# A change to a kernel

A Trainium2 kernel in raw Bass. Each change is traced through the code before it is run; then its result is given, and at the end why.

## The inputs

From the reference program:

~~~python
D_MODEL = 1024
BATCH = 1
SEQ = 512
DEPTH = 1
MEM_LEN = 256
ROPE_THETA = 500000.0
EPS = 1e-6
NEG = -1e30
Q_BLOCK = 128
N_BRANCH = 3
BRANCH_WIDTH = 512
A_HEADS = 8
A_HEAD_DIM = 64
A_ROT = A_HEAD_DIM // 4
IDX_HEADS = 8
IDX_DIM = 64
IDX_ROT = IDX_DIM // 4
TOPK_MAX = 256
B_HEADS = 8
B_NOPE = 64
B_ROPE = 32
B_VDIM = 64
B_QK = B_NOPE + B_ROPE
B_Q_RANK = 384
B_KV_RANK = 256
M_HEADS = 4
M_HEAD_DIM = 128
SPLITS = (
    A_HEADS * A_HEAD_DIM,
    A_HEADS * A_HEAD_DIM,
    A_HEADS * A_HEAD_DIM,
    IDX_HEADS * IDX_DIM,
    IDX_DIM,
    IDX_HEADS,
    BRANCH_WIDTH,
    B_Q_RANK,
    B_KV_RANK,
    B_ROPE,
    BRANCH_WIDTH,
    M_HEADS * M_HEAD_DIM,
    BRANCH_WIDTH,
    N_BRANCH * D_MODEL,
)
D_IN = (4 * A_HEADS * A_HEAD_DIM + IDX_DIM + IDX_HEADS + BRANCH_WIDTH
        + B_Q_RANK + B_KV_RANK + B_ROPE + BRANCH_WIDTH
        + M_HEADS * M_HEAD_DIM + BRANCH_WIDTH + N_BRANCH * D_MODEL)
POOL_WINDOWS = (2, 4, 8, 16)
N_HEADS = 16
def setup_inputs(seed=0):
    out = dict(first_inputs(seed))
    for name, value in second_inputs(seed + 1).items():
        if name != "x":
            out[name + "_2"] = value
    return out
def setup_inputs(seed=0):
    import zlib
    import numpy as np
    out = dict(_drawn_inputs(seed))
    spreads = {}
    factors = {'g_norm': 8.0,
     'g_qn_a': 8.0,
     'g_kn_a': 8.0,
     'g_cq': 8.0,
     'g_ckv': 8.0,
     'g_qn_b': 8.0,
     'g_kn_b': 8.0,
     'g_mem': 8.0,
     'g_qn_m': 8.0,
     'g_kn_m': 8.0,
     'pe_k_2': 64.0,
     'pe_v_2': 30.28,
     'norm_mix_2': 8.0,
     'w_in_2': 5.917,
     'w_pool_2': 6.052,
     'pool_scale_2': 8.0,
     'w_ck1_2': 8.0,
     'w_ck2_2': 8.0,
     'w_cv1_2': 8.0,
     'w_cv2_2': 8.0,
     'w_proj_pool_2': 6.054,
     'w_proj_nsa_2': 8.0,
     'w_out_2': 5.795,
     'norm_mlp_2': 64.0,
     'w_ff1_2': 8.0,
     'w_ff2_2': 8.0}
    for name, (base, spread) in spreads.items():
        noise = np.random.default_rng([zlib.crc32(name.encode()), seed]).standard_normal(out[name].shape)
        drawn = base * np.exp(spread * noise) if base else spread * noise
        out[name] = __import__('jax').numpy.asarray(drawn.astype(out[name].dtype))
    for name, factor in factors.items():
        out[name] = (out[name] * factor).astype(out[name].dtype)
    return out
~~~

## The kernel

This version passes the check below. Parts that the changes do not touch are left out, as marked.

~~~python
from contextlib import ExitStack
import itertools
import numpy as np
import concourse.bass as bass
from concourse import mybir
ALU = mybir.AluOpType
ACT = mybir.ActivationFunctionType
AX = mybir.AxisListType
F32 = mybir.dt.float32
F32R = mybir.dt.float32r
I32 = mybir.dt.int32
P = 128
S = 512
# ... lines 14 to 24 left out
QA, KA, VA, QI, KI, WI, ZA, CQ, CKV, KR, ZB, QM, ZM, GATES = (
# ... lines 26 to 31 left out
W1C = 2352
POOLC, WPOOLC = 3376, 3648
GATED2 = 512
# ... lines 35 to 49 stand in the diff
RING = 4
IN1_AT, IN1_COL, MEM_AT = (0, 1, 2, 3, 4, 5, 8, 9, 10, 11), (3, 4, 0, 1, 2, 5, 6, 7, 8, 9), (6, 7)
# ... lines 52 to 54 left out
STRIPS = ("A" * 12 + "D" + "AAAA" + "D" + "DD" + "DDDD" * 2 + "DD" + "A" * 6 + "D" * 8 + "DD"
# ... lines 56 to 107 left out
    return sum(who in g for g in GROUP_OF[:through + 1])
# ... lines 109 to 117 left out
def wait(eng, sem, value):
    if not isinstance(value, int) or value > 0:
        eng.wait_ge(sem, value)
def constants():
# ... lines 122 to 129 left out
    pos = (np.arange(TT)[None, :] * P + p[:, None]).astype(np.float64)
# ... lines 131 to 141 left out
    first, rest, halo = (np.zeros((P, 4, n)) for n in (P, P, 16))
# ... lines 143 to 154 left out
def two_block_kernel(
# ... lines 156 to 159 left out
    with ExitStack() as ctx:
# ... lines 161 to 164 left out
        def place(name, shape, dt=F32, where=None):
# ... lines 166 to 171 left out
        proj = place("proj", [P, TT, GATES])
# ... lines 173 to 258 left out
        ident = col["ident"]
# ... lines 260 to 265 left out
        rows = {}
        v_c = place("v_c", [P, TT, P])
        for name, src, w in (("qb", g_qn_b[0:1, 64:96], 0), ("kb", g_kn_b[0:1, 64:96], 32),
                             ("qa", g_qn_a[0:1, 0:16], 64), ("ka", g_kn_a[0:1, 0:16], 80)):
# ... lines 270 to 315 left out
        bank = [ctx.enter_context(nc.psum_tensor(f"bank{i}", [P, 512], F32)) for i in range(8)]
# ... lines 317 to 333 left out
        sem = {n: ctx.enter_context(nc.semaphore(n)) for n in names}
        landed_lo = [ctx.enter_context(nc.semaphore(f"landed_lo{i}")) for i in range(RING)]
        landed = [ctx.enter_context(nc.semaphore(f"landed{i}")) for i in range(RING)]
        UNITS, PASSES = [], []
        STAGE_UNITS, STAGE_PASSES = {}, {}
        def add_pass(stage, units, **empty):
            STAGE_UNITS.setdefault(stage, [len(UNITS), 0])
            STAGE_PASSES.setdefault(stage, [len(PASSES), 0])
            for j, u in enumerate(units):
                UNITS.append(dict(dict(start=True, stop=True, gate=None, k_lo=None), **u,
                                  pas=len(PASSES), first=j == 0, last=j == len(units) - 1))
            PASSES.append(dict(last=len(UNITS) - 1, **empty))
            STAGE_UNITS[stage][1] = len(UNITS)
            STAGE_PASSES[stage][1] = len(PASSES)
# ... lines 348 to 353 stand in the diff
            o = 0 if i == 1 else 256 if i == 2 else 640
# ... lines 355 to 357 left out
        def unit(h, i, width=64, **rest):
            return dict(rows=half_rows(h) if width == 64 else slice(0, P), cols=slice(i * P, (i + 1) * P), **rest)
# ... lines 360 to 365 left out
        for pair in range(HEADS // 2):
            add_pass("b", [
                unit(h, i, q=q_t[0:96, h % 4, i * P:(i + 1) * P], k=k_t[0:96, h % 4, 0:(i + 1) * P],
                     mask=causal_mask(i), n=(i + 1) * P, scale=96 ** -0.5,
# ... lines 370 to 372 left out
        for h in range(4):
            add_pass("b", [unit(h, i, width=P, q=q_t[:, h, i * P:(i + 1) * P], k=k_t[:, h, 0:256],
                                mask=causal[:, 0:256], n=256, scale=P ** -0.5,
                                v=[kvm[:, t, 512 + P * h:512 + P * h + P] for t in range(2)]) for i in range(TT)],
                     z=proj[:, h, ZM:ZM + S], y=proj[:, h, ZM:ZM + S])
        def nsa_unit(g, pair, i, kind, odd):
            h = 2 * pair + odd
            u = dict(q=queries2[g][h][:, i * P:(i + 1) * P], scale=64 ** -0.5, stop=kind == 2,
                     start=pair % 2 == 0 and i == LARGE_SMALL[0] and kind == 1,
                     gate=gsig[:, i, 24 * g + 3 * h + kind:24 * g + 3 * h + kind + 1])
            vc = (VS2, VW2)[kind - 1] + 64 * g
            k_hi, k_lo = (part[:, 0:max(i + 1, 2) * P] for part in keys2[g][kind - 1])
            u.update(k=k_hi, k_lo=k_lo, n=(i + 1) * P, mask=causal_mask(i),
                     v=[proj[:, t, vc:vc + 64] for t in range(i + 1)])
            return unit(h, i, **u)
# ... lines 388 to 395 stand in the diff
                more = [proj[:, t, QA:QA + S] for t in range(4)]
            elif stage == "n":
                more = [proj[:, t, W1C:W1C + S] for t in range(4)]
            else:
                flat_sc = sc[:].rearrange("p a b -> p (a b)")
                small = [allow[:, 256 * k:256 * k + 256] for k in range(4)]
                return ([flat_sc[:, S * k:S * k + S] for k in range(2)] + small[0:2]
                        + [flat_sc[:, 1024 + 384 * k:1408 + 384 * k] for k in range(2)] + small[2:4])
            return [sc[:, k, :] for k in range(4)] + more
        def prob_slots(stage):
            if stage == "a":
# ... lines 407 to 424 stand in the diff
        def entry(stage, pos):
            order = ORDER[stage]
            return order[pos] if 0 <= pos < len(order) else None
# ... lines 428 to 437 stand in the diff
        def turn_of(e):
            k = TURNS.index(e)
            return k, k - 4 if e[0] == "m" else int(e[1])
        def key_turns(e):
            return sum(t in KEY_TURNS for t in TURNS[:TURNS.index(e) + 1])
# ... lines 443 to 449 stand in the diff
        block = ctx.enter_context(nc.Block())
# ... lines 451 to 453 left out
        def _(sp):
# ... lines 455 to 462 left out
                    sp.wait_ge(sem["pair_used"], p - (RING - 1))
# ... lines 464 to 484 left out
            for src in (norm_mix_2[0].rearrange("(r c) -> r c", c=P), norm_mlp_2[0].rearrange("(r c) -> r c", c=P),
# ... lines 486 to 488 left out
                sp.dma_start(vec_b[r:r + src.shape[0], :], src).then_inc(sem["vec_in"], 16)
                r += src.shape[0]
            sp.wait_ge(sem["half_set"], 1)
            for r, c, src in ((0, 0, g_qn_b[0:1, 0:64]), (1, 0, g_kn_b[0:1, 0:64]),
# ... lines 493 to 495 left out
                sp.dma_start(vec_b[r:r + 1, c:c + src.shape[1]], src).then_inc(sem["gains_in"], 16)
            sp.dma_start(proj[:, 0:2, 2792:2792 + D], mem[0].rearrange("(t p) d -> p t d", p=P)).then_inc(sem["mem_in"], 16)
            for dst, src in rows.values():
                sp.dma_start(dst[:], src.to_broadcast(dst.shape)).then_inc(sem["row_in"], 16)
# ... lines 500 to 545 left out
                        sp.wait_ge(sem["pair_used"], p - (RING - 1))
# ... lines 547 to 580 left out
            sp.wait_ge(sem["applied"], len(UNITS))
# ... lines 582 to 590 left out
            def ff2_quarters(f):
                b11, b12, b21, b22 = (0, "b11", 0, 0), (1, "b12", 0, 1), (2, "b21", 1, 0), (3, "b22", 1, 1)
                for n, name, q, s in (b11, b12, b22, b21) if isinstance(f, int) else (b11, b12, b21, b22):
                    if not isinstance(f, int):
                        sp.wait_ge(sem["product_done"], f * 7 + (PRODUCTS.index(RAW_FREE[name]) - 6))
# ... lines 596 to 615 left out
        def _(pool):
# ... lines 617 to 625 left out
            def split(p, slot, halves, width, first=0):
                pool.wait_ge(sem["hi_made"], splits_through(p, first))
                pool.tensor_tensor(w_lo[:, slot, 0:halves, 0:width], raw[:, slot, 0:halves, 0:width],
                                   w_hi[:, slot, 0:halves, 0:width].bitcast(F32), ALU.subtract).then_inc(sem["lo_made"], 1)
# ... lines 630 to 646 left out
            def attention(stage):
                slots = sc_slots(stage)
                u0 = STAGE_UNITS[stage][0]
                for u in range(*STAGE_UNITS[stage]):
                    w = UNITS[u]
                    if stage == "n" and (u - u0) % 2 == 0 and (u - u0) // 2 in CMP_NORM:
                        n = CMP_NORM.index((u - u0) // 2)
                        z = of_quad(n)
                        pool.wait_ge(sem["cmp_rsum"], n + 1)
# ... lines 656 to 664 stand in the diff
                    v = slots[u % SC][:, 0:w["n"]]
                    pool.wait_ge(sem["rsums"], u // 2 + 1)
                    gate = 1.0 if w["gate"] is None else w["gate"]
                    pool.tensor_scalar(v, v, rsum[:, u % SC:u % SC + 1], gate, ALU.mult, ALU.mult)\
# ... lines 669 to 703 left out
            def split_out(p0):
                for i, m in enumerate(OUT_PRODUCTS):
                    if m not in OF_SUMS:
                        for p in (p0 + 2 * i, p0 + 2 * i + 1):
                            split(p, p % RING, 2, S)
# ... lines 709 to 712 left out
            split_run(PAIR_IN2 + 4, PAIR_M2, IN2_W)
            split_run(PAIR_M2, PAIR_M2 + 12, S)
# ... lines 715 to 720 stand in the diff
            inv_sqrt(4)
            def items_lo(i, t):
                pool.wait_ge(sem["item_lo"], at(i, lambda j: 5 * t(j) + 5))
                for m in ITEMS_P:
                    pool.wait_ge(sem["item_hi"], at(i, lambda j: 7 * t(j) + ITEMS.index(m) + 1))
# ... lines 726 to 740 left out
        def _(pe):
# ... lines 742 to 745 left out
            def group(name, n, work):
                t = GROUPS[name] + n
                if t >= 2:
                    for who, s in (("A", "group_a"), ("D", "group_d")):
                        if who in GROUP_OF[t - 2]:
                            pe.wait_ge(sem[s], groups_emptied(who, t - 2))
                work(bank[group_bank(name, n)]).then_inc(sem["group_done"], 1)
            def scores_taken(stage):
                wait(pe, sem["masked"], STAGE_UNITS[stage][1])
            def passes_emptied(stage):
                pe.wait_ge(sem["o_emptied"], STAGE_PASSES[stage][1])
            def transposes(pieces):
                def work(b):
                    o = 0
                    for src, k, m in pieces:
                        ins = pe.transpose(b[0:m, o:o + k], src, ident[0:k, 0:k])
                        o += k
                    return ins
# ... lines 764 to 773 left out
            def free_banks(i, strip):
                s0 = strip(i if isinstance(i, int) else 1) - 2
                if s0 >= 0:
                    who = STRIPS[s0]
                    pe.wait_ge(sem["emptied_a" if who == "A" else "emptied_d"],
# ... lines 779 to 790 left out
                    ins.then_inc(sem["pair_used" if n else "strip_half"], 1)
# ... lines 792 to 824 left out
                    ins.then_inc(sem["pair_used"], 1)
# ... lines 826 to 843 left out
            def low_landed(p):
                pe.wait_ge(landed_lo[p % RING], 16 * sum(t <= p and t % RING == p % RING for t in SUM_PAIRS))
            def out_products(n, s, p0):
                a_hi, a_lo = xt
                for i, m in enumerate(OUT_PRODUCTS):
# ... lines 849 to 860 left out
                    for q in range(2):
                        p = p0 + 2 * i + q
                        slot = p % RING
                        for j, (rows, whole) in enumerate(((rows_hi, w_hi), (rows_lo, w_hi), (rows_hi, w_lo))):
# ... lines 865 to 868 left out
                            if j < 2 and m in S_ORDER:
                                pe.wait_ge(sem[("sums_hi", "sums_lo")[j]], 4 * n + S_ORDER.index(m) + 1)
# ... lines 871 to 877 left out
                        ins.then_inc(sem["pair_used"], 1)
# ... lines 879 to 881 left out
            def raw_parts(r):
                def before(kt):
# ... lines 884 to 893 left out
                    if r == 2 and kt == 7:
# ... lines 895 to 913 stand in the diff
            def mem_strip(b):
# ... lines 915 to 954 left out
            def turn_z(n, first):
                pe.wait_ge(sem["z_ready"], n + 1)
                wait(pe, sem["zt_emptied"], 4 * n)
# ... lines 958 to 1008 left out
                ins.then_inc(sem["pair_used"], 1)
# ... lines 1010 to 1039 left out
                in1(j)
            in1(9, a_columns)
# ... lines 1042 to 1051 stand in the diff
                nt = len(w["v"])
                n = min(P, w["n"] - t * P)
                ins = pe.matmul(bank[4 + w["pas"] % 2][w["rows"], w["cols"]], w["v"][t], src[0:n, t * P:(t + 1) * P],
# ... lines 1055 to 1068 stand in the diff
            def turn_compressed(g, quad, first_pass):
                pe.wait_ge(sem["cmp_normed"], 2 * g + quad + 1)
                if g == 0 and quad == 0:
                    strip_scaled(STRIP_M2 + 3)
                pe.wait_ge(sem["o_emptied"], first_pass + quad)
                for i in range(TT):
                    ins = pe.transpose(bank[4 + (first_pass + 1 - quad) % 2][:, i * P:(i + 1) * P],
                                       proj[:, i, KC2 + P * quad:KC2 + P * quad + P], ident)
                ins.then_inc(sem["cmp_t"], 1)
            def apply_compressed(g, quad, pas):
                pe.wait_ge(sem["cmp_copied_d" if quad else "cmp_copied_a"], g + 1)
                pe.wait_ge(sem["o_emptied"], pas)
                for half_ in range(2):
                    r = half_rows(half_)
                    pe.matmul(bank[4 + (pas + half_) % 2][:], v_c[r, 2 * g + half_, :], probs_c[r, :, P * quad:P * quad + P],
                              start=half_ == 1, stop=False, skip_group_check=True)
# ... lines 1085 to 1092 stand in the diff
            def turn_heads(e, banks):
                k, h = turn_of(e)
# ... lines 1095 to 1100 left out
                elif e in KEY_TURNS:
                    transposes([(kvm[:, t, P * (h + j):P * (h + j) + P], P, P) for j in range(2) for t in range(2)])\
                        (bank[banks[1]]).then_inc(sem["heads_turned"], 1)
# ... lines 1104 to 1110 stand in the diff
                    position(stage, pos)
# ... lines 1112 to 1167 stand in the diff
                    w = UNITS[one]
                    if w["first"] and w["pas"] >= 2:
# ... lines 1170 to 1172 left out
                    p_one, p_two = prob_of[one % len(prob_of)], prob_of[two % len(prob_of)]
# ... lines 1174 to 1260 left out
            def second(k):
                def work(b):
                    for g in range(2):
                        for j in range(2):
                            c = 64 * k + NCMP * g
                            ins = pe.matmul(b[0:NCMP, 64 * g:64 * g + 64], hid_t[:, j, c:c + NCMP],
                                            wc2[:, k, j, :], start=j == 0, stop=j == 1)
                    return ins
# ... lines 1269 to 1291 left out
            def means(g):
                def work(b):
                    c = slice(U2 + P * g, U2 + P * g + P)
                    for t in range(TT):
                        w = proj[:, g, POOLC + P * (t > 0):POOLC + P * (t > 0) + P]
                        pe.matmul(b[:, t * P:t * P + P], proj[:, t, c], w, start=t == 0, stop=False,
                                  skip_group_check=True)
                    for t in range(1, TT):
                        ins = pe.matmul(b[:, t * P:t * P + 16], proj[:, t - 1, c],
                                        proj[:, g, POOLC + 2 * P:POOLC + 2 * P + 16], start=False, stop=t == TT - 1,
                                        skip_group_check=True)
                    return ins
# ... lines 1304 to 1359 left out
            pe.wait_ge(sem["cmp_evicted"], 2)
# ... lines 1361 to 1363 left out
            pe.wait_ge(sem["cmp_taken"], 2)
# ... lines 1365 to 1403 left out
            def seven_products(i, parity, t):
# ... lines 1405 to 1409 left out
                for m in PRODUCTS:
                    n = ITEMS.index(m)
                    pe.wait_ge(sem["item_hi"], at(i, lambda j: 7 * t(j) + n + 1))
                    if m in ITEMS_P:
                        pe.wait_ge(sem["item_lo_p"], at(i, lambda j: 2 * t(j) + ITEMS_P.index(m) + 1))
                    else:
                        pe.wait_ge(sem["item_lo"], at(i, lambda j: 5 * t(j) + ITEMS_D.index(m) + 1))
# ... lines 1417 to 1458 left out
        def _(act):
# ... lines 1460 to 1470 left out
            def next_hi(p, width):
                part_hi(p, p % RING, 2, width)
# ... lines 1473 to 1476 left out
                act.wait_ge(sem["pair_used"], at(i, lambda j: strip_end(s(j))))
# ... lines 1478 to 1482 left out
                    act.wait_ge(sem["pair_used"], pair + 10)
                act.mul(xt_hi[:, k, :], bank[k if r else k % 4][:], vec[:, v + k:v + k + 1]).then_inc(sem["xt_hi"], 1)
            def row_squares(t, src, c, before):
                wait(act, sem["squares"], before)
# ... lines 1487 to 1506 left out
            def queries_hi(name, k, parts):
                b = group_wait(name, k)
                act.activation(parts[2 * k][0:64], b[0:64, :], ACT.Copy).then_inc(sem["first_half_hi"], 1)
                act.activation(parts[2 * k + 1][64:128], b[64:128, :], ACT.Copy).then_inc(sem["group_a"], 1)
            def keys_hi(name, k, r, parts):
                b = group_wait(name, k)
                act.activation(parts[0][0:64], b[r, :], ACT.Copy)
                act.activation(parts[0][64:128], b[r, :], ACT.Copy).then_inc(sem["group_a"], 1)
# ... lines 1515 to 1551 left out
            act.activation(vec[:, 0:16], b[:, 0:16], ACT.Copy).then_inc(sem["group_a"], 1)
            act.wait_ge(sem["group_a"], 1)
            for q in range(4):
                for k in (2 * q, 2 * q + 1):
                    turned_hi(0, k, VEC["norm"])
                if q == 0:
                    act.wait_ge(landed[0], 16)
                    for k, made in enumerate(("first_hi", "hi_made")):
                        act.activation(w_hi[:, 0, k, :], raw[:, 0, k, :], ACT.Copy).then_inc(sem[made], 1)
# ... lines 1561 to 1581 left out
            act.activation(vec[:, 16:79], b[:, 0:63], ACT.Copy).then_inc(sem["group_a"], 1)
# ... lines 1583 to 1597 left out
            act.activation(r_rows1[:], b[:], ACT.Copy).then_inc(sem["group_a"], 1)
# ... lines 1599 to 1677 left out
            def attention(stage):
                p0, p1 = pairs_in(stage)
                sc_of, prob_of = sc_slots(stage), prob_slots(stage)
                nsa = stage == "n"
                def exps(u):
                    act.wait_ge(sem["masked"], u + 1)
                    v = sc_of[u % SC][:, 0:UNITS[u]["n"]]
# ... lines 1685 to 1700 stand in the diff
                        t = e - p0 - 20
                        if t == 0:
                            act.wait_ge(sem["o_emptied"], STAGE_PASSES["a"][1] + HEADS // 2)
                        act.activation(ys_a[0][:, t, :], proj[:, t, YTA:YTA + S], ACT.Copy).then_inc(sem["ysa_hi"], 1)
                    if is_step(e):
# ... lines 1706 to 1708 left out
                    if nsa and is_step(e) and e - p0 in CMP_T[0::2]:
                        g = CMP_T[0::2].index(e - p0)
# ... lines 1711 to 1723 stand in the diff
                        continue
                    if pos != 2:
                        exps(2 * e + 1)
                    for n in range(4):
                        if nsa and e - p0 == CMP_EXP[n]:
                            v = sc_c[:, :, of_quad(n)]
# ... lines 1730 to 1736 stand in the diff
                k, h = turn_of(e)
                act.wait_ge(sem["heads_turned"], k + key_turns(e) + (e not in KEY_TURNS))
                if e[0] == "m":
                    ins = act.mul(q_t[:, h, :], bank[b][:], vec[:, VEC["qm"]:VEC["qm"] + 1])
# ... lines 1741 to 1748 stand in the diff
            yt = {"ya": proj[:, :, YTA:YTA + S], "yb": proj[:, :, YTB:YTB + S], "ym": proj[:, :, YTM:YTM + S]}
            def empty_uq(b):
                banks = strip_wait(0, lambda j: STRIP_UQ + 2 * b)
                for t in range(TT):
                    ins = act.activation(proj[:, t, QB + 384 * b:QB + 384 * b + 384], banks[t][:, 0:384], ACT.Copy)
# ... lines 1754 to 1765 left out
            def head_gain(r, h, who):
                b = group_wait(f"b{r}", 2 * h + (who == "k"))
# ... lines 1768 to 1772 left out
            act.activation(yt["ya"], proj[:, :, ZA:ZA + S], ACT.Copy).then_inc(sem["y_moved"], 1)
# ... lines 1774 to 1802 left out
                    act.wait_ge(sem["pair_used"], strip_end(STRIP_OUT1 + 1))
# ... lines 1804 to 1809 left out
            def chunk_high(c):
                act.wait_ge(sem["chunk_summed"], 3 * c + 3)
                act.activation(chunk[CHUNK_BUFFER[c]][2], chunk[CHUNK_BUFFER[c]][0], ACT.Copy).then_inc(sem["chunk_hi"], 1)
# ... lines 1813 to 1829 left out
            for n, name in enumerate(("ya", "yb", "ym")):
                if n == 1:
                    act.wait_ge(sem["o_emptied"], STAGE_PASSES["b"][1])
                if n:
                    act.activation(ys[n % 2][0][:], yt[name], ACT.Copy).then_inc(sem["ys_hi"], 1)
# ... lines 1835 to 1856 left out
            act.wait_ge(sem["pair_used"], strip_end(STRIP_OUT1 - 3))
# ... lines 1858 to 1897 left out
            def mean_out(g):
                b = group_wait("pd", g)
                act.activation(d_t[:, g, :], b[:], ACT.Copy).then_inc(sem["group_a"], 1)
# ... lines 1901 to 1926 left out
            act.activation(r_rows[:], b[:], ACT.Copy).then_inc(sem["group_a"], 1)
# ... lines 1928 to 2006 left out
            act.wait_ge(sem["pair_used"], strip_end(STRIP_OUT2 - 3))
# ... lines 2008 to 2011 left out
            act.activation(r_rows[:], bank[4][:], ACT.Copy).then_inc(sem["r_kept"], 1)
# ... lines 2013 to 2015 left out
            def rows_hi(i, t):
# ... lines 2017 to 2019 left out
                act.activation(a1_hi[:], h_raw[:, :, 0:256], ACT.Copy).then_inc(sem["h_hi"], 1)
                act.activation(a22_hi[:], h_raw[:, 2:4, 256:512], ACT.Copy).then_inc(sem["h_hi"], 1)
                act.wait_ge(sem["h_summed"], at(i, lambda j: t(j) + 1))
                act.activation(s_hi[:], h_sums[:], ACT.Copy).then_inc(sem["h_hi"], 1)
            def items_hi(i, t):
                for m in ITEMS:
# ... lines 2026 to 2029 left out
                    else:
                        act.wait_ge(sem["t_made"], at(i, lambda j: 4 * t(j) + ("t1", "b12", "t2", "t4").index(name) + 1))
                    act.activation(item_hi[m][:], quarter[name][:], ACT.Copy).then_inc(sem["item_hi"], 1)
# ... lines 2033 to 2043 left out
            act.wait_ge(sem["pair_used"], PAIR_LAST)
            for half_ in (slice(0, 2), slice(2, 4)):
                act.activation(h_last[0][:, half_], h_raw[:, half_], ACT.Copy).then_inc(sem["h_hi"], 1)
# ... lines 2047 to 2064 left out
        def _(dve):
# ... lines 2066 to 2074 left out
                dve.wait_ge(sem["pair_used"], at(i, lambda j: strip_end(s(j))))
# ... lines 2076 to 2209 left out
            index = {1: allow[:, 0:256], 2: allow[:, 256:640], 3: allow[:, 640:1152]}
# ... lines 2211 to 2261 left out
            for n, (c, w) in enumerate(((CQ, 384), (CKV, 256))):
# ... lines 2263 to 2265 left out
            head_scale(kvm[:, :, 0:512].rearrange("p t (h d) -> p t h d", h=4), 4, P, 0)
# ... lines 2267 to 2284 stand in the diff
                        dve.wait_ge(sem["exps"], 2 * p + 2)
# ... lines 2286 to 2307 stand in the diff
                        empty_entrance(stage, (2, 3))
                    if stage != "b" and pos in (AHEAD + 1, AHEAD + 2):
# ... lines 2310 to 2323 stand in the diff
                        dve.wait_ge(sem["ysa_hi"], t + 1)
                        dve.tensor_tensor(ys_a[1][:, t, :], proj[:, t, YTA:YTA + S], ys_a[0][:, t, :].bitcast(F32), ALU.subtract)\
                           .then_inc(sem["ysa_lo"], 1)
                    if nsa and is_step(e):
                        for n in range(4):
                            if e - p0 == CMP_MAX[n]:
# ... lines 2330 to 2357 left out
            def take_compressed(g, quad, banks):
                mask = col["cmask"].rearrange("p (t n) -> p t n", t=TT).unsqueeze(2).to_broadcast([P, TT, 4, 32])
                dve.wait_ge(sem["cmp_turned"], 2 * g + quad + 1)
                dve.tensor_tensor(sc_c[:, :, 4 * quad:4 * quad + 4],
                                  bank[banks[quad]][:].rearrange("p (t h n) -> p t h n", t=TT, h=4),
                                  mask, ALU.add).then_inc(sem["cmp_taken"], 1)
            def largest_compressed(n):
                dve.wait_ge(sem["cmp_taken"], n + 1)
# ... lines 2366 to 2380 left out
                dve.wait_ge(sem["applied"], w["last"] + 1)
# ... lines 2382 to 2421 left out
                dve.wait_ge(sem["pair_used"], strip_end(STRIP_UQ + 2))
# ... lines 2423 to 2447 left out
                    ins.then_inc(sem["gate_half"], 1)
# ... lines 2449 to 2503 left out
            def add_out(n, s, m):
                i = OUT_PRODUCTS.index(m)
                dve.wait_ge(sem["pair_used"], strip_end(s - 1) + 2 * i + 2)
                wait(dve, sem["out_added"], 7 * n + i)
# ... lines 2508 to 2676 left out
            def hidden(i, f):
                banks = strip_wait(i, lambda j: STRIP_FF + f(j))
                wait(dve, sem["h_hi"], at(i, lambda j: 3 * f(j)))
                wait(dve, sem["h_lo"], at(i, lambda j: 3 * f(j)))
# ... lines 2681 to 2696 left out
            def add_product(i, t, m, banks):
                dve.wait_ge(sem["product_done"], at(i, lambda j: 7 * t(j) + PRODUCTS.index(m) + 1))
# ... lines 2699 to 2728 left out
            def weights_lo(i, t):
                for m in ITEMS_D:
                    dve.wait_ge(sem["item_hi"], at(i, lambda j: 7 * t(j) + ITEMS.index(m) + 1))
# ... lines 2732 to 2820 left out
~~~

## The check

Each version is built for the chip and then run in the instruction-level simulator with its race detector on. The run must end, and the outputs must be finite and agree with the reference within bounds. A version can fail by a data race, a semaphore race, a deadlock, NaN or inf, wrong values, a read of memory that it has not written, or a refusal by the build. The simulator fills memory that was never written with NaN and refuses most reads of bytes that still belong to an earlier tile.

## Change 1, to the kernel above

~~~diff
--- before.py
+++ after.py
@@ -35,15 +35,15 @@
 NCMP = 31
 HEADS = 8
 WINDOWS = (2, 4, 8, 16)
-SC, LAG_T, AHEAD = 8, 3, 3
+SC, LAG, AHEAD = 8, {"a": 3, "b": 3, "n": 4}, 3
 LARGE_SMALL = (3, 0, 2, 1)
 PER_GROUP = 32
-CMP_KEYS, CMP_ROWS = 22, 23
+CMP_KEYS, CMP_ROWS, CMP_BANK = (19, 23), (27, 31), 2
 TURNS = ("q4", "q5", "q6", "q7", "m0", "m1", "m2", "m3")
 TURN_BEFORE = {6: TURNS[0:2], 10: TURNS[2:4], 14: TURNS[4:6], 18: TURNS[6:8]}
 KEY_TURNS = ("q4", "q5", "q6", "q7", "m0", "m2")
-CMP_MAX, CMP_SHIFT, CMP_EXP = (1, 1, 25, 31), (1, 1, 27, 35), (1, 1, 29, 37)
-CMP_SUM, CMP_NORM, CMP_T = (2, 9, 33, 41), (4, 11, 35, 43), (7, 15, 39, 47)
+CMP_MAX, CMP_SHIFT, CMP_EXP = (1, 1, 27, 35), (1, 1, 31, 39), (1, 1, 33, 41)
+CMP_SUM, CMP_NORM, CMP_T = (3, 11, 35, 43), (5, 13, 37, 45), (11, 19, 43, 51)
 SCORE_BANKS, TURN_BANK = ((0, 1), (2, 3)), 6
 PAIR_GATE0, PAIR_UQ, PAIR_UKV, PAIR_GATE1, PAIR_MERGE, PAIR_OUT1, PAIR_IN2, PAIR_M2, PAIR_OUT2, PAIR_FF = (
     48, 52, 54, 58, 54, 90, 104, 128, 156, 170)
@@ -348,6 +348,10 @@
         def score_banks(stage, pos):
             first = {0: (4, 5), 1: (6, 7), 2: (4, 5)}.get(pos) if stage == "b" else None
             return first or SCORE_BANKS[pos % 2]
+        def score_places(stage, pos):
+            if stage == "n":
+                return (((0, 0), (1, 0)), ((2, 0), (2, 256)), ((3, 0), (0, 0)), ((1, 0), (1, 256)))[pos % 4]
+            return [(b, 0) for b in score_banks(stage, pos)]
         def causal_mask(i):
             return causal[:, (TT - 1 - i) * P:S]
         def allow_mask(i):
@@ -388,8 +392,7 @@
         for g in range(2):
             for pair in range(HEADS // 2):
                 add_pass("n", [nsa_unit(g, pair, i, kind, odd)
-                               for large, small in (LARGE_SMALL[0:2], LARGE_SMALL[2:4])
-                               for kind in (1, 2) for i in (large, small) for odd in range(2)],
+                               for kind in (1, 2) for i in LARGE_SMALL for odd in range(2)],
                          z=None, y=proj[:, pair, Q2 + S * g:Q2 + S * g + S])
         def sc_slots(stage):
             if stage == "a":
@@ -407,18 +410,23 @@
                 more = [proj[:, 3, QI:QI + P], proj[:, 3, KA:KA + P]]
                 more += [proj[:, t, c:c + w] for t, (c, w) in enumerate(((2720, 384), (2744, 384), (2640, 256), (2664, 256)))]
             elif stage == "n":
-                more = [proj[:, t, W1C + S:W1C + 2 * S] for t in range(4)]
+                more = [proj[:, t, W1C + S + a:W1C + S + b] for a, b in ((0, P), (P, S)) for t in range(2)]
+                more += [proj[:, 2, W1C + S + a:W1C + S + a + 256] for a in (0, 256)]
             else:
                 more = [sc[:].rearrange("p a b -> p (a b)")[:, 1792:2048], prob_small[:]]
                 more += [proj[:, t, c:c + w] for t, (c, w) in enumerate(((KB, 384), (KB, 384), (KB + 80, 256), (KB + 104, 256)))]
             return [prob_t[:, k, :] for k in range(2)] + more
+        def copied_to(homes, u):
+            n = UNITS[u]["n"]
+            if place_of(u // 2) == 2:
+                side = (u - 4) % 2
+                return proj[:, side, W1C + S:W1C + 2 * S]
+            return homes[u % len(homes)][:, 0:n]
         def pairs_in(stage):
             u0, u1 = STAGE_UNITS[stage]
             return u0 // 2, u1 // 2
         ORDER = {stage: list(range(*pairs_in(stage))) for stage in STAGE_UNITS}
         p_n = pairs_in("n")[0]
-        ORDER["n"].insert(ORDER["n"].index(p_n + CMP_KEYS), "keys")
-        ORDER["n"].insert(ORDER["n"].index(p_n + CMP_ROWS), "rows")
         for step_, turns in TURN_BEFORE.items():
             where = ORDER["b"].index(pairs_in("b")[0] + step_)
             ORDER["b"][where:where] = turns
@@ -428,10 +436,16 @@
         def is_step(e):
             return isinstance(e, int)
         def applied_at(stage, pos):
-            both = (pos - 1, pos) if pos % 2 else ()
-            return [p for p in (entry(stage, q) for q in both) if is_step(p)]
+            if stage == "n":
+                rest = pos == len(ORDER[stage]) + LAG[stage]
+                of = range(pos - 8, pos - 4) if pos % 4 == 3 else (pos - 5,) if rest else ()
+            else:
+                of = (pos - LAG[stage] - 2, pos - LAG[stage] - 1) if pos % 2 == 0 else ()
+            return [p for p in (entry(stage, q) for q in of) if is_step(p)]
+        def place_of(p):
+            return (p - p_n) % 4 if p >= p_n else None
         def heads_first(stage, pos):
-            behind = [entry(stage, pos - LAG_T - n) for n in (2, 3)]
+            behind = [entry(stage, pos - LAG[stage] - n) for n in (2, 3)]
             return stage == "b" and pos % 2 == 0 and all(e in TURNS for e in behind)
         def turns_first(stage, pos):
             return pos % 2 == 0 and not heads_first(stage, pos)
@@ -443,7 +457,9 @@
         def copier(u):
             return "D" if u % 2 == 0 else "A"
         def copies(who, through):
-            return sum(copier(u) == who for u in range(through + 1))
+            if place_of(through // 2) == 1:
+                through += 2
+            return sum(copier(u) == who and place_of(u // 2) != 1 for u in range(through + 1))
         def wait_copied(eng, u):
             if u >= 0:
                 eng.wait_ge(sem["copied_d" if copier(u) == "D" else "copied_a"], copies(copier(u), u))
@@ -656,9 +672,6 @@
                         pool.tensor_tensor(sc_c[:, :, z], sc_c[:, :, z],
                                            csum[:, :, z].unsqueeze(3).to_broadcast([P, TT, HEADS // 2, 32]), ALU.mult)\
                             .then_inc(sem["cmp_normed"], 1)
-                    if stage == "n" and u - u0 == 2 * CMP_KEYS:
-                        for p in (PAIR_M2 + 14, PAIR_M2 + 15):
-                            split(p, p % RING, 2, S)
                     if stage == "b" and u - u0 in (20, 28):
                         p = PAIR_MERGE + (10 if u - u0 == 20 else 11)
                         split(p, p % RING, 2, S)
@@ -715,6 +728,8 @@
             for p in range(PAIR_M2 + 12, PAIR_M2 + 14):
                 split(p, p % RING, 2, S)
             attention("n")
+            for p in range(PAIR_M2 + 14, PAIR_M2 + 16):
+                split(p, p % RING, 2, S)
             split_run(PAIR_M2 + 16, PAIR_OUT2, S)
             split_out(PAIR_OUT2)
             split_run(PAIR_FF, PAIR_FF + 4, S)
@@ -895,19 +910,28 @@
                         pe.wait_ge(sem["r_spread"], 2)
                         transposes([(r_cols[:, t, :], P, P) for t in range(TT)])(bank[4]).then_inc(sem["r_turned"], 1)
                 return before
-            def scores(u, b):
+            def scores(u, b, c=0):
                 w = UNITS[u]
-                o = bank[b][:, 0:w["k"].shape[-1]]
+                o = bank[b][:, c:c + w["k"].shape[-1]]
                 ins = pe.matmul(o, w["q"], w["k"], start=True, stop=w["k_lo"] is None)
                 if w["k_lo"] is not None:
                     ins = pe.matmul(o, w["q"], w["k_lo"], start=False, stop=True)
                 ins.then_inc(sem["scores"], 1)
             def step_scores(stage, pos):
-                p, banks = entry(stage, pos), score_banks(stage, pos)
-                if pos == 2:
+                p, places = entry(stage, pos), score_places(stage, pos)
+                u0 = STAGE_UNITS[stage][0]
+                if pos == 2 and stage != "n":
                     pe.wait_ge(sem["masked"], 2 * entry(stage, 0) + 2)
-                scores(2 * p, banks[0])
-                scores(2 * p + 1, banks[1])
+                for n, (b, c) in enumerate(places):
+                    if stage == "n":
+                        units_back = ((3, 2), (7, 8), (7, 4), (5, 6))[pos % 4][n]
+                        if 2 * p + n - units_back >= u0:
+                            pe.wait_ge(sem["masked"], 2 * p + n - units_back + 1)
+                    if stage == "n" and pos % 4 == 1 and n == 0:
+                        for steps_, s in ((CMP_KEYS, "cmp_evicted"), (CMP_ROWS, "cmp_taken")):
+                            if pos - 2 in steps_:
+                                pe.wait_ge(sem[s], 3 + steps_.index(pos - 2))
+                    scores(2 * p + n, b, c)
             xt = (xt_hi, xt_lo)
             def in1(j, before=None):
                 strip(0, lambda _: IN1_AT[j], lambda _: 4 * IN1_AT[j], 4, xt, in1_width(IN1_AT[j]), False, before=before)
@@ -1042,10 +1066,10 @@
             pe.wait_ge(sem["zt_emptied"], 4)
             entry_strip(STRIP_GATE0, PAIR_GATE0, 4, xt, rank_columns)
             def turn(u, src):
-                n_all = UNITS[u]["n"]
+                n_all, c = UNITS[u]["n"], P if place_of(u // 2) == 2 else 0
                 for t in range(-(-n_all // P)):
                     n = min(P, n_all - t * P)
-                    ins = pe.transpose(bank[TURN_BANK + u % 2][0:n, t * P:(t + 1) * P], src[:, t * P:t * P + n], ident)
+                    ins = pe.transpose(bank[TURN_BANK + u % 2][0:n, c + t * P:c + (t + 1) * P], src[:, t * P:t * P + n], ident)
                 ins.then_inc(sem["probs_t"], 1)
             def apply_tile(u, t, src):
                 w = UNITS[u]
@@ -1055,14 +1079,14 @@
                                 start=w["start"] and t == 0, stop=w["stop"] and t == nt - 1, skip_group_check=True)
                 if t == nt - 1:
                     ins.then_inc(sem["applied"], 1)
-            def compressed_keys(g, banks):
-                for quad in range(2):
+            def compressed_keys(g, banks, quads=(0, 1)):
+                for quad in quads:
                     for j in range(4):
                         ins = pe.matmul(bank[banks[quad]][32 * j:32 * j + 32, :], kc_t[:, g, :],
                                         queries2[g][4 * quad + j].bitcast(F32), start=True, stop=True, skip_group_check=True)
                     ins.then_inc(sem["cmp_scores"], 1)
-            def compressed_rows(g, banks):
-                for quad in range(2):
+            def compressed_rows(g, banks, quads=(0, 1)):
+                for quad in quads:
                     pe.wait_ge(sem["cmp_evicted"], 2 * g + quad + 1)
                     transposes([(cmp_rows[:, quad, i * P:i * P + P], P, P) for i in range(TT)])(bank[banks[quad]])\
                         .then_inc(sem["cmp_turned"], 1)
@@ -1085,8 +1109,9 @@
             def turn_step(stage, pos):
                 p, sc_of = entry(stage, pos), sc_slots(stage)
                 if is_step(p):
-                    wait_copied(pe, 2 * p - 2)
-                    wait_copied(pe, 2 * p - 1)
+                    if place_of(p) != 2:
+                        wait_copied(pe, 2 * p - 2)
+                        wait_copied(pe, 2 * p - 1)
                     for u in (2 * p, 2 * p + 1):
                         pe.wait_ge(sem["normed"], u + 1)
                         turn(u, sc_of[u % SC])
@@ -1104,7 +1129,6 @@
             def heads_kept(e):
                 pe.wait_ge(sem["heads_a"], TURNS.index(e) + 1)
                 pe.wait_ge(sem["heads_d"], key_turns(e))
-            LAG_PV = LAG_T + 1
             ENTRY = {"a": (STRIP_GATE0, 1), "b": (STRIP_GATE1, 3), "n": (STRIP_M2 + 3, 4)}
             def attention(stage):
                 for pos in range(len(ORDER[stage])):
@@ -1112,56 +1136,53 @@
             def drained(stage, then=None):
                 n = len(ORDER[stage])
                 def before(kt):
-                    for pos in {0: (n,), 1: (n + 1, n + 2), 2: (n + 3,)}.get(kt, ()):
+                    for pos in {0: (n,), 1: (n + 1, n + 2), 2: (n + 3,), 3: (n + 4,)[:LAG[stage] - 3]}.get(kt, ()):
                         position(stage, pos)
                     if then is not None:
                         then(kt)
                 return before
             def position(stage, pos):
                 p0, p1 = pairs_in(stage)
-                prob_of = prob_slots(stage)
+                prob_of, lag = prob_slots(stage), LAG[stage]
                 nsa = stage == "n"
                 entry_strip_, half_no = ENTRY[stage]
                 e, two_back = entry(stage, pos), entry(stage, pos - 2)
-                entering = pos == LAG_T
+                entering = pos == lag
                 if entering:
-                    wait(pe, sem["masked"], 2 * two_back + 2)
+                    if not nsa:
+                        wait(pe, sem["masked"], 2 * two_back + 2)
                     if stage != "b":
                         pe.wait_ge(sem["gate_half"], half_no)
                 if turns_first(stage, pos) or entering:
-                    turn_step(stage, pos - LAG_T)
+                    turn_step(stage, pos - lag)
                 if entering and stage == "b":
                     pe.wait_ge(sem["gate_half"], half_no)
-                if pos == LAG_T + 1 and stage == "b":
+                if pos == lag + 1 and stage == "b":
                     strip_scaled(entry_strip_)
                 if e is not None and pos >= AHEAD:
-                    if two_back == "keys":
-                        pe.wait_ge(sem["cmp_evicted"], 4)
-                    elif two_back == "rows":
-                        pe.wait_ge(sem["cmp_taken"], 4)
-                    elif two_back in TURNS:
+                    if two_back in TURNS:
                         heads_kept(two_back)
-                    elif two_back is not None:
+                    elif two_back is not None and not nsa:
                         wait(pe, sem["masked"], 2 * two_back + 2)
-                    if e == "keys":
-                        compressed_keys(1, score_banks(stage, pos))
-                    elif e == "rows":
-                        compressed_rows(1, score_banks(stage, pos))
-                    elif e in TURNS:
+                    if e in TURNS:
                         turn_heads(e, score_banks(stage, pos))
                     else:
                         if stage == "b" and e - p0 in (8, 12, 16, 20):
                             heads_kept(TURNS[(e - p0 - 8) // 2 + 1])
                         step_scores(stage, pos)
                 if nsa and is_step(e):
+                    for steps_, work in ((CMP_KEYS, compressed_keys), (CMP_ROWS, compressed_rows)):
+                        if pos in steps_:
+                            pe.wait_ge(sem["masked"], 2 * entry(stage, pos - 2) + 2)
+                            work(1, (CMP_BANK, CMP_BANK), (steps_.index(pos),))
                     if e - p0 in CMP_T:
                         n = CMP_T.index(e - p0)
                         turn_compressed(n // 2, n % 2, UNITS[2 * p0]["pas"] + 4 * (n // 2))
                 if not (turns_first(stage, pos) or entering):
-                    turn_step(stage, pos - LAG_T)
-                if pos == LAG_PV + 1 and stage != "b":
+                    turn_step(stage, pos - lag)
+                if pos == (7 if nsa else 5) and stage != "b":
                     pe.wait_ge(sem["gate_half"], half_no + 1)
-                for p in applied_at(stage, pos - LAG_PV):
+                for p in applied_at(stage, pos):
                     one, two = 2 * p, 2 * p + 1
                     wait_copied(pe, one)
                     wait_copied(pe, two)
@@ -1685,16 +1706,17 @@
                     act.activation(v, v, ACT.Exp, scale=-1.0, bias=negmax[:, u % SC:u % SC + 1],
                                    accum_out=sums[:, u % SC:u % SC + 1]).then_inc(sem["exps"], 1)
                 def copy_turned(p):
-                    if is_step(p):
+                    if is_step(p) and place_of(p) != 1:
                         u = 2 * p + 1
-                        w = UNITS[u]
                         act.wait_ge(sem["probs_t"], u + 1)
                         wait(act, sem["applied"], u - len(prob_of) + 1)
-                        n, r = (w["n"], P) if w["n"] >= P else (P, w["n"])
-                        act.activation(prob_of[u % len(prob_of)][0:r, 0:n], bank[TURN_BANK + u % 2][0:r, 0:n], ACT.Copy)\
-                           .then_inc(sem["copied_a"], 1)
-                for pos in range(len(ORDER[stage]) + LAG_T):
-                    e, p = entry(stage, pos), entry(stage, pos - LAG_T)
+                        home = copied_to(prob_of, u)
+                        act.activation(home, bank[TURN_BANK + u % 2][:, 0:home.shape[-1]], ACT.Copy).then_inc(sem["copied_a"], 1)
+                lag = LAG[stage]
+                for pos in range(len(ORDER[stage]) + lag):
+                    e, p = entry(stage, pos), entry(stage, pos - lag)
+                    if nsa and pos in (len(ORDER[stage]) + 1, len(ORDER[stage]) + 3):
+                        next_hi(PAIR_M2 + (14 if pos == len(ORDER[stage]) + 1 else 15), S)
                     if pos % 2 == 0:
                         copy_turned(p)
                     if stage == "b" and is_step(e) and e - p0 in (20, 21, 22, 23):
@@ -1711,13 +1733,10 @@
                         act.wait_ge(sem["cmp_t"], 2 * g + 1)
                         o = bank[4 + (UNITS[2 * p0]["pas"] + 4 * g + 1) % 2][:].rearrange("p (t n) -> p t n", t=TT)
                         act.activation(probs_c[:, :, 0:P], o, ACT.Copy).then_inc(sem["cmp_copied_a"], 1)
-                    if e == "keys":
-                        for p in (PAIR_M2 + 14, PAIR_M2 + 15):
-                            next_hi(p, S)
                     if pos % 2 == 0 and not heads_first(stage, pos + 2):
-                        copy_turned(entry(stage, pos + 1 - LAG_T))
-                    if e == "keys":
-                        keep_compressed(1, score_banks(stage, pos))
+                        copy_turned(entry(stage, pos + 1 - lag))
+                    if nsa and pos in CMP_KEYS:
+                        keep_compressed(1, (CMP_BANK, CMP_BANK), (CMP_KEYS.index(pos),))
                     if e in TURNS:
                         keep_queries(e, score_banks(stage, pos)[0])
                     if not is_step(e):
@@ -1730,7 +1749,7 @@
                             act.wait_ge(sem["cmp_shifted"], n + 1)
                             act.activation(v, v, ACT.Exp).then_inc(sem["cmp_exp"], 1)
                     if pos % 2 == 0 and heads_first(stage, pos + 2):
-                        copy_turned(entry(stage, pos + 1 - LAG_T))
+                        copy_turned(entry(stage, pos + 1 - lag))
                     if stage == "b" and e - p0 in (7, 11):
                         next_hi(PAIR_MERGE + (10 if e - p0 == 7 else 11), S)
             def keep_queries(e, b):
@@ -1741,8 +1760,8 @@
                 else:
                     ins = act.mul(q_t[0:96, h % 4, :], bank[b][0:96, :], vec[0:96, VEC["qb"]:VEC["qb"] + 1])
                 ins.then_inc(sem["heads_a"], 1)
-            def keep_compressed(g, banks):
-                for quad in range(2):
+            def keep_compressed(g, banks, quads=(0, 1)):
+                for quad in quads:
                     act.wait_ge(sem["cmp_scores"], 2 * g + quad + 1)
                     act.mul(cmp_rows[:, quad, :], bank[banks[quad]][:], 64 ** -0.5).then_inc(sem["cmp_evicted"], 1)
             attention("a")
@@ -2267,18 +2286,19 @@
             head_scale(heads(QM, 4, P), 4, P, 16)
             def mask_step(stage, pos):
                 p, sc_of = entry(stage, pos), sc_slots(stage)
-                for u, b in zip((2 * p, 2 * p + 1), score_banks(stage, pos)):
+                places = score_places(stage, pos)
+                for u, (b, c) in zip((2 * p, 2 * p + 1), places):
                     w = UNITS[u]
-                    dve.wait_ge(sem["scores"], u + 1)
+                    dve.wait_ge(sem["scores"], 2 * p + 2 if places[0][0] == places[1][0] else u + 1)
                     wait(dve, sem["probs_t"], u - SC + 1)
-                    dve.tensor_tensor_reduce(sc_of[u % SC][:, 0:w["n"]], bank[b][:, 0:w["n"]], w["mask"],
+                    dve.tensor_tensor_reduce(sc_of[u % SC][:, 0:w["n"]], bank[b][:, c:c + w["n"]], w["mask"],
                                              -w["scale"], BIG, ALU.add, ALU.min, negmax[:, u % SC:u % SC + 1])\
                        .then_inc(sem["masked"], 1)
             def attention(stage):
                 p0, p1 = pairs_in(stage)
                 prob_of = prob_slots(stage)
-                LAG_EMPTY = LAG_T + 3
-                nsa = stage == "n"
+                nsa, lag = stage == "n", LAG[stage]
+                lag_empty = 9 if nsa else lag + 3
                 def sums_inverse(p):
                     if is_step(p):
                         c = 2 * p % SC
@@ -2286,22 +2306,20 @@
                         wait(dve, sem["normed"], 2 * p + 2 - SC)
                         dve.reciprocal(rsum[:, c:c + 2], sums[:, c:c + 2]).then_inc(sem["rsums"], 1)
                 def copy_turned(p):
-                    if is_step(p):
+                    if is_step(p) and place_of(p) != 1:
                         u = 2 * p
-                        w = UNITS[u]
                         dve.wait_ge(sem["probs_t"], u + 1)
                         wait(dve, sem["applied"], u - len(prob_of) + 1)
-                        n, r = (w["n"], P) if w["n"] >= P else (P, w["n"])
-                        dve.tensor_copy(prob_of[u % len(prob_of)][0:r, 0:n], bank[TURN_BANK + u % 2][0:r, 0:n])\
-                           .then_inc(sem["copied_d"], 1)
-                for pos in range(len(ORDER[stage]) + LAG_EMPTY):
+                        home = copied_to(prob_of, u)
+                        dve.tensor_copy(home, bank[TURN_BANK + u % 2][:, 0:home.shape[-1]]).then_inc(sem["copied_d"], 1)
+                for pos in range(len(ORDER[stage]) + lag_empty):
                     e = entry(stage, pos)
                     if pos == AHEAD:
                         sums_inverse(entry(stage, pos - 1))
                         if stage == "b":
                             empty_entrance(stage, (0, 1))
-                    copy_turned(entry(stage, pos - LAG_T))
-                    emptied_pair = entry(stage, pos - LAG_EMPTY)
+                    copy_turned(entry(stage, pos - lag))
+                    emptied_pair = entry(stage, pos - lag_empty)
                     if is_step(emptied_pair) and UNITS[2 * emptied_pair + 1]["last"]:
                         empty(UNITS[2 * emptied_pair + 1]["pas"])
                     if pos == AHEAD - 1:
@@ -2310,14 +2328,12 @@
                         empty_entrance(stage, (pos - AHEAD - 1,))
                     if e in KEY_TURNS:
                         keep_keys(e, score_banks(stage, pos)[1])
-                    if e == "rows":
-                        take_compressed(1, 0, score_banks(stage, pos))
-                        sums_inverse(entry(stage, pos - 1))
-                        take_compressed(1, 1, score_banks(stage, pos))
                     if is_step(e):
                         mask_step(stage, pos)
-                    if pos != AHEAD and e != "rows":
+                    if pos != AHEAD:
                         sums_inverse(entry(stage, pos - 1))
+                    if nsa and pos in CMP_ROWS:
+                        take_compressed(1, CMP_ROWS.index(pos), (CMP_BANK, CMP_BANK))
                     last_pos = pos - ORDER[stage].index(p1 - 4) - 1
                     if stage == "b" and 0 <= last_pos < TT:
                         t = last_pos
~~~

### Trace

1. The diff, hunk by hunk.
   - Constants: `LAG` becomes a dict (a 3, b 3, n 4), `CMP_KEYS`/`CMP_ROWS` become positions, `CMP_BANK` is 2, and the `CMP_*` steps move.
   - `score_places`: new bank and column homes for stage n scores.
   - Unit order in n: kind, then i in (3, 0, 2, 1), then odd.
   - `prob_slots("n")`: eight slots. `copied_to` merges places 1 and 2 into one 512-column copy.
   - "keys" and "rows" leave `ORDER["n"]`. `applied_at` is rewritten for all stages. `place_of` is new.
   - `copies` skips place 1.
   - Pool: the split of PAIR_M2+14 and +15 moves to after attention.
   - PE: `scores` takes a column, `step_scores` has new `masked` waits, `turn` has an offset, the compressed work goes by quad, and `drained` and `position` are rewritten.
   - ACT and DVE: copies through `copied_to`, `next_hi` at the tail, `take_compressed` by quad, `lag_empty` 9 for n.

2. Stage n score banks. Places are pos%4 = 0: banks 0, 1; 1: bank 2 at columns 0 and 256; 2: banks 3, 0; 3: bank 1 at 0 and 256. At pos%4 = 0, bank 0 was last used by unit 2p-3 (back 3) and bank 1 by 2p-1 (back 2 from 2p+1). At 1, bank 2 was last used by 2p-7, which backs 7 and 8 both give. At 2, bank 3 was last used by 2p-8 (the wait covers 2p-7) and bank 0 by 2p-4 (the wait covers 2p-3). At 3, bank 1 was last used by 2p-5 (backs 5 and 6). A shared bank could let DVE read during the second unit's matmul; `2 * p + 2 if places[0][0] == places[1][0]` holds both reads until both units are scored.

3. Does bank 2 collide with the compressed work? Position 19 waits `masked` for step 17, the last user. Position 21 waits `cmp_evicted` 3, and 25 waits 4. Rows at 27 and 31 are followed by `cmp_taken` 3 at 29 and 4 at 33. Every handover has a wait.

4. Probability copies in n. Stage a supplies 32 units if it has the usual eight heads by four tiles, and b supplies 32 + 16, so u0 = 80 and slots align modulo 8. Units 2, 3 go to columns 0:128 of `proj` rows 0, 1; units 4, 5 go to 128:512. `turn` puts place 2 at c = 128, and `copied_to` copies all 512 columns. `copies` for place 1 counts through u+2, hence unit 2 waits for unit 4's copy. Overwriting unit u-10's piece needs it applied; `u - len(prob_of) + 1` means unit u-8 is done, which covers it.

5. Stage n application. Position 7 takes -1 to 2 (so 0, 1, 2), 11 takes 3 to 6, 63 takes 55 to 58, 67 takes 59 to 62, and 68 = 64+4 takes 63. `drained` runs `(n + 4,)[:LAG[stage] - 3]`, so 68 exists for n. DVE's copy of step 7 at position 11 wants step 3 applied, which PE does at 11 after turning step 7. No cycle appears there. The exact call site of `apply_compressed` is left out.

6. Stages a and b application. The old call was `applied_at(stage, pos - LAG_PV)` with LAG_PV 4 and `both = (pos - 1, pos) if pos % 2`. Hence position 5 applied (0, 1), 7 applied (2, 3), and 19 applied (14, 15). The new line is `of = (pos - LAG[stage] - 2, pos - LAG[stage] - 1) if pos % 2 == 0 else ()`. With lag 3, position 4 gives (-1, 0), 6 gives (1, 2), and 18 gives (13, 14). So the parity has flipped, and step 0 is applied one position earlier.

7. Is position 4 legal for the accumulator bank? The guard is `if pos == (7 if nsa else 5) and stage != "b": pe.wait_ge(sem["gate_half"], half_no + 1)`. In stage a it runs at position 5, after step 0 has been applied. The old guard also stood at 5 (LAG_PV + 1), just before the first application. Step 0 belongs to pass 0 and writes `bank[4 + w["pas"] % 2]`, bank 4.

   On DVE, `if stage != "b" and pos in (AHEAD + 1, AHEAD + 2)` calls `empty_entrance(stage, (pos - AHEAD - 1,))`, so entrance parts 0 and 1 are emptied at DVE positions 4 and 5. Parts 2, 3 at DVE position 2 release turn banks 6 and 7, through `gate_half` 1 at PE position 3. The body of `empty_entrance` is left out, but the two-part guard matches parts 0, 1 with banks 4, 5, the ones the application writes.

8. Could another wait order them? At PE position 4: turning step 1 waits for the copies of step 0, made at DVE position 3 and ACT position 2. Scores wait `masked` for step 2, DVE position 2. Applying step 0 waits `wait_copied` for units 0 and 1, which is no later. The printed `w["first"] and w["pas"] >= 2` condition excludes pass 0. DVE at position 4 first runs `copy_turned(entry(stage, pos - lag))`, step 1, which itself waits on PE's turn at position 4. Its entrance read therefore follows that turn and is unordered with PE's matmul into bank 4. The Trainium skill's PSUM page says that a TensorE write and a VectorE access to one bank and quadrant must be kept apart by semaphores, because the hardware does not arbitrate. The suspicion stands: the step 0 matmul also overwrites gate data not yet evacuated.

9. The tail of stage a. With 16 entries, `drained` runs positions 16, 17, 18 and 19; `(n + 4,)[:0]` is empty. The last even one, 18, applies 13 and 14. Step 15 needs position 20, which never runs. Its pass then never reaches `dve.wait_ge(sem["applied"], w["last"] + 1)`, and `passes_emptied` waits for ever. Stage b, with 24 steps plus 8 turns = 32 entries, has the same gap at entry 31.

10. Remaining places. ACT's `next_hi` for +14 and +15 at positions 65 and 67 precedes the Pool splits, which wait `hi_made`; positions 64 to 68 sit at kt 0 to 3 and use pairs 12 and 13 if two kt share a pair. `CMP_MAX` 27 follows the take at DVE 27 in program order. Last `empty` of n: 63 + 9 = 72, inside range(73).

11. Weighing. Two faults come from the same parity line. The unordered write of bank 4 against DVE's entrance read occurs at position 4 of stage a, on every schedule, since no semaphore orders it. The missing last application hangs the run later, at the end of stage a. The race should be reported first; the hang is the alternative if the detector does not stop there.

Verdict before the run: it fails with a data race (chance of passing: 3 in 100).

### Result

The version failed with a data race.

~~~text
PsumBankConflict: PSUM bank conflict (core 0): DVE READ(bank4) and the earlier PE WRITE(bank4) both use PSUM bank 4, partitions 0-31, and nothing orders them: the earlier instruction is PE instruction #1376 and engine DVE is only synchronized with PE instructions through #1366.
Prior Instruction I-3146 :  PE Matmult out=[dt.float32@bank4_set+384:[[512, 64], [1, 128]]] in=[dt.float32@prob_t_79_set+384:[[1024, 128], [1, 128]], dt.float32@proj_49_set+15544:[[19360, 128], [1, 64]]] start_tensor_calc=False stop_tensor_calc=True tile_size=(128, 64) tile_position=(0, 0)  update:S[applied]++1
Current Instruction I-11963 : DVE TensorTensor wait:S[pair_used]>=52 out=[dt.float32@mix2_56_set:[[4096, 128], [1, 512]]] in=[dt.float32@bank4_set:[[512, 128], [1, 512]], dt.float32@r_rows1_131_set:[[512, 128], [1, 512]]] op=AluOpType.mult  update:S[gate_half]++1
~~~

## Trying a fix

Steps 6 to 8 already found this. PE #1376, the `applied` matmul at `bank4_set+384`, is unit 0's last tile, applied at position 4. DVE's `r_rows1` read of `bank4_set` is the unfinished entrance. The `pos % 2 == 0` line must select odd positions, behind the `gate_half` wait.

~~~diff
--- before.py
+++ after.py
@@ -441,5 +441,5 @@
                 of = range(pos - 8, pos - 4) if pos % 4 == 3 else (pos - 5,) if rest else ()
             else:
-                of = (pos - LAG[stage] - 2, pos - LAG[stage] - 1) if pos % 2 == 0 else ()
+                of = (pos - LAG[stage] - 2, pos - LAG[stage] - 1) if pos % 2 == 1 else ()
             return [p for p in (entry(stage, q) for q in of) if is_step(p)]
         def place_of(p):
~~~

Position 5 again applies steps 0 and 1 after the `gate_half` wait. Positions 19 and 35 apply the last pairs of stages a and b, so the hang of step 9 goes too. The main risk is stage n, which this run never reached: its shared score banks, merged copies, compressed turns and tail splits. The printed waits there trace without a cycle, and only left-out lines could spoil it. Chance of passing: 85 in 100.

The patched version passed the check.

The run confirms that odd positions clear the conflict and that all of the stages end with right values; the patched version was not run on a chip. The patch cures the fault and gives up only the shifted pairing in stages a and b, which applied even entries one position earlier and odd entries one position later, while stage n's regrouping stays. The body of `empty_entrance` is left out, but the message ties the DVE read to stage a's entrance: it waits for `pair_used` >= 52, the end of the four pairs from `PAIR_GATE0` = 48, and it raises `gate_half`. No other printed line has the slip.

## Why change 1 failed

The rule is the PSUM page's, cited in step 8: a TensorE write and a VectorE access to one bank and quadrant need a semaphore between them. Before the change, the first application came at position 5, behind the second `gate_half` wait. A chip would be harmed too: the matmul can overwrite gate sums not yet evacuated, and a collision raises `PSUM_COLLISION`, with colliding reads mostly returning wrong data.

The trace in hindsight. Steps 6 to 8 decided it: the flipped parity, and the guard left at position 5. The message bears out step 7's inference that an entrance part emptied there sits in bank 4, though it names no part.

The hang of step 9 does not need the left-out call site of `passes_emptied`. With 32 units in stage a, a count that rests on its left-out `add_pass` lines, DVE's last `empty` of that stage waits for 32 while PE has applied 30. Units of stage b cannot raise the count, because PE applies them only after copies that DVE makes later in its own stream. Apart from that, `sp.wait_ge(sem["applied"], len(UNITS))` could never be met, since all positions together apply only 204 of 208 units. The hang was never seen in a run, as the race stopped the failing version first.

The patched version lacks it, since position 19 applies (14, 15) and position 35 covers entries 30 and 31.

To carry over. When a schedule helper stops receiving a shifted position and takes the raw one, recompute its parity test and list the first and last positions at which it acts. Check the first against the semaphore wait that frees its PSUM bank, and the last against the end of the drain loop.
